# Two gated feed-forward layers around a mixer of two chunked recurrent branches

A Trainium2 kernel in Tile, and a series of changes to it. Each change is traced through the code, then its result is given.

`ffn1` and `ffn2` run the feed-forward layers on TensorE with weights and activations split into high and low float32r parts, and `middle` runs the mixer between them. `middle` walks `schedule()` over 16 steps (two segments of `NJ` = 8), and each `REGULAR` pass mixes actions of step `it` with `operands+` and `inverses+` of the next step and `new_b++` and `new_a++` of the one after. TensorE writes PSUM tiles of the pools `mm`, `mx` and `ch`, ScalarE and VectorE move them to SBUF, and DMAs on the sync queue load weights and carry scratch to DRAM. Tiles of one tag share that tag's slots, and the framework derives waits from the reads and writes of tiles.

## The inputs

The reference program's inputs, by name, type and shape:

~~~text
x: float32 [1, 1024, 1024]
meta_tokens: float32 [16, 1024]
ffn1_norm: float32 [1, 1024]
ffn1_w_gu: float32 [1, 1024, 5632]
ffn1_w_down: float32 [1, 2816, 1024]
mix_norm: float32 [1, 1024]
w_in: float32 [1, 1024, 9520]
a_conv_w: float32 [1, 4, 3072]
a_log_rate: float32 [1, 8]
a_dt_bias: float32 [1, 8]
a_out_norm: float32 [1, 128]
b_shift_mu: float32 [1, 3360]
b_w0: float32 [1, 1024]
b_w_up: float32 [1, 64, 1024]
b_a0: float32 [1, 1024]
b_a_up: float32 [1, 64, 1024]
b_g_up: float32 [1, 160, 1024]
b_k_k: float32 [1, 1024]
b_k_a: float32 [1, 1024]
b_r_k: float32 [1, 16, 64]
b_ln_gain: float32 [1, 1024]
b_ln_bias: float32 [1, 1024]
w_out: float32 [1, 1024, 1024]
ffn2_norm: float32 [1, 1024]
ffn2_w_gu: float32 [1, 1024, 5632]
ffn2_w_down: float32 [1, 2816, 1024]
final_norm: float32 [1024]
~~~

## The kernel

This version passes the check below. Parts that the changes do not touch are left out, as marked.

~~~python
import math
from contextlib import ExitStack
import numpy as np
import concourse.bass as bass
import concourse.tile as tile
from concourse import mybir
F32 = mybir.dt.float32
F32R = mybir.dt.float32r
AF = mybir.ActivationFunctionType
ALU = mybir.AluOpType
P = 128
D = 1024
KD = D // P
NMETA = 16
SEQ = 1024
T = NMETA + SEQ
DFF = 2816
NF = DFF // P
GROUPS = [6, 6, 5, 5]
SEGS = [(512, 528, 16), (0, 512, 0)]
ROW = lambda n: -(-n // 64) * 64
FULL = 512
CB = 64
NCB = FULL // CB
CA = 128
NCA = FULL // CA
NPAIR = NCB // 2
NT = NCB + NCA
NBLK = 4 * NT
HS = (slice(0, 64), slice(64, 128))
EO = (slice(0, NCB, 2), slice(1, NCB, 2))
CDEC = math.exp(-0.5)
EPS = 1e-6
NJ = 8
WB = 2
AHEAD = 1
S1 = 3
HK = KD // 2
HF = NF // 2
NTMP = 8
PK = {}
# ... lines 42 to 47 left out
NPK = _c
CK = {}
# ... lines 50 to 54 left out
NCK = _c
NSB = CK["rsA"][0]
def shape_constants():
    c = np.zeros((P, NCK), np.float32)
    def put(name, a):
        o, w = CK[name]
        c[: a.shape[0], o : o + w] = a
# ... lines 62 to 76 left out
    put("rsB", np.tile(rs, (P, 1)))
# ... lines 78 to 80 left out
    put("rsA", np.tile(rs, (P, 1)))
# ... lines 82 to 89 left out
def build(tc, nc, a):
    ctx = ExitStack()
    with ctx:
# ... lines 93 to 95 left out
        pad = ctx.enter_context(tc.tile_pool(name="pad", bufs=1, side="right"))
        nc.vector.memset(pad.tile([P, 24], F32, name="pad"), 0.0)
        const = ctx.enter_context(tc.tile_pool(name="const", bufs=1))
        wp = ctx.enter_context(tc.tile_pool(name="wp", bufs=2))
        dram = ctx.enter_context(tc.tile_pool(name="dram", bufs=1, space=bass.MemoryType.DRAM))
# ... lines 101 to 103 left out
        ones = const.tile([P, P], F32, name="ones")
        nc.gpsimd.dma_start(ones, a["ck"][:, :P])
        g.pk = const.tile([P, NPK], F32, name="pk")
        nc.gpsimd.dma_start(g.pk, a["pk"])
        def pv(n):
            o, w = PK[n]
            return g.pk[:, o : o + w]
# ... lines 111 to 116 left out
        hdr = [dram.tile([KD, P, sn], F32, name=f"hdr{s}") for s, (_, sn, _) in enumerate(SEGS)]
        mdr = [dram.tile([NJ, P, FULL], F32, name=f"mdr{s}") for s in range(2)]
        g.hdr, g.mdr = hdr, mdr
        g.sdr = dram.tile([NJ, P, P + CB], F32, name="sdr")
        g.gdr = [dram.tile([NJ, FULL], F32, name=f"gdr{s}") for s in range(2)]
        g.rdr = dram.tile([P, FULL], F32, name="rdr")
        g.h2dr = dram.tile([KD, P, FULL], F32, name="h2dr")
        g.h3dr = dram.tile([KD, P, FULL], F32, name="h3dr")
        g.hid = dram.tile([NF, P, T], F32, name="hid")
# ... lines 126 to 129 left out
def split(g, src, hi, lo, eng=None, hi_eng=None):
    if hi_eng:
        hi_eng.tensor_copy(hi, src)
    else:
        g.nc.scalar.activation(hi, src, AF.Copy)
    (eng or g.nc.vector).tensor_tensor(lo, src, hi.bitcast(F32), op=ALU.subtract)
LORA = (56, 57, 58)
USES = {"segment": LORA, "new_b": (48, 40, 32), "new_a": (8, 0, 16), "gates": (24, 59, 67)}
def schedule():
    last = 2 * NJ - 1
    yield "segment", 0
    for it in range(2):
        for act in FIRST[it].split():
            yield act, it
    for it in range(last + 1):
        order = {NJ - 2: BEFORE_SWITCH, NJ - 1: SWITCH, last - 1: LAST_BUT_ONE, last: FINAL}.get(it, REGULAR)
        for act in order.split():
            if act == "segment":
                yield act, 1
            else:
                yield act.rstrip("+"), it + act.count("+")
FIRST = "new_b new_a operands inverses", "new_b new_a"
REGULAR = "merge_blocks transitions merge_a operands+ inverses+ chains gates finish new_b++ new_a++"
BEFORE_SWITCH = "merge_blocks transitions merge_a operands+ inverses+ chains gates finish gates+ segment new_b++ new_a++"
SWITCH = "merge_blocks transitions merge_a operands+ inverses+ chains finish new_b++ new_a++"
LAST_BUT_ONE = "merge_blocks transitions merge_a operands+ inverses+ chains gates finish"
FINAL = "gates merge_blocks transitions merge_a chains fill finish"
def weight_order():
    def down_order(n):
        f = 0
        for G in GROUPS:
            for _ in range(2 if f + G == NF else 1):
                for m in range(KD):
                    yield f"wdn{n}", (m, slice(None), slice(f, f + G)), G
            f += G
    def tiles(cts, j=0):
        for ct in cts:
            yield "win", (ct + j % NJ,), KD
    yield from down_order(1)
    for act, it in schedule():
        yield from tiles(USES.get(act, ()), 0 if act == "segment" else it)
    for _ in range(2):
        for m in range(KD):
            yield "wout", (m,), KD
    yield None
    yield from down_order(2)
def fetchw(g):
    if not g.worder[g.wfetched]:
        del g.worder[g.wfetched]
    name, idx, kk = g.worder[g.wfetched]
    g.wfetched += 1
    raw = g.wp.tile([P, KD, P], F32, name="wraw", tag="wraw", bufs=2)
    g.nc.sync.dma_start(raw[:, :kk, :], g.a[name][idx])
    w = g.wp.tile([P, 2, KD, P], F32R, name="w", tag="w", bufs=WB)
    split(g, raw[:, :kk, :], w[:, 0, :kk, :], w[:, 1, :kk, :])
    g.wready.append((name, idx, w))
def loadw(g, name, *idx):
    while g.wfetched < min(g.wused + 1 + AHEAD, len(g.worder)) and g.worder[g.wfetched]:
        fetchw(g)
    g.wused += 1
    n, i, w = g.wready.pop(0)
    assert (n, i) == (name, idx)
    return w
def main_banks(g, w, n, banks=6):
    g.mmctx.close()
    g.mmw = w
    pool = lambda name, bufs: g.mmctx.enter_context(
        g.tc.tile_pool(name=name, bufs=bufs, space=bass.MemoryType.PSUM, reuse_waits="tile"))
    g.mm = pool("mm", n)
    g.mx = pool("mx", banks - n * w)
def mm_tile(g, name, n=512, first=256):
    t = g.mm.tile([P, 512 * g.mmw], F32, name=name, tag="mm")
    o = 512 - first if n > 512 else 0
    return t[:, o : o + n]
def mm3(g, ps, w, kk, rhs):
    n = 3 * kk
    i = 0
    for k in range(kk):
        hi, lo = rhs(k)
        for l, r in ((w[:, 0, k, :], hi), (w[:, 0, k, :], lo), (w[:, 1, k, :], hi)):
            g.nc.tensor.matmul(ps, lhsT=l, rhs=r, start=i == 0, stop=i == n - 1)
            i += 1
class Rms:
    def __init__(self, g, sq, n, add_on=None):
        self.g, self.sq, self.n, self.acc, self.k = g, sq, n, None, 0
        self.eng = add_on or g.nc.vector
    def square(self, src):
        t = self.sq()
        self.g.nc.scalar.activation(t[:, : self.n], src, AF.Square)
        return t
    def add(self, src):
        t = self.square(src)
        if self.acc is not None:
            nxt = self.sq()
            self.eng.tensor_tensor(nxt[:, : self.n], self.acc[:, : self.n], t[:, : self.n], op=ALU.add)
            t = nxt
        self.acc = t
    def finish(self, out, last=None):
        g, nc = self.g, self.g.nc
        ts = [self.acc] + ([] if last is None else [self.square(last)])
        for c0, cn in halves(self.n):
            ps = g.mx.tile([P, 512], F32, name="nps", tag="mx")
            for i, t in enumerate(ts):
                nc.tensor.matmul(ps[:, :cn], lhsT=g.C("ones"), rhs=t[:, c0 : c0 + cn],
                                 start=i == 0, stop=i == len(ts) - 1)
            nc.scalar.activation(out[:, c0 : c0 + cn], ps[:, :cn], AF.Ln, bias=g.V("eps"), scale=1.0 / D)
        nc.scalar.activation(out[:, : self.n], out[:, : self.n], AF.Exp, scale=-0.5)
def ga_tile(g, n, name):
    return g.ga.tile([P, n], F32, name=name, tag="ga", bufs=6)
def rstd(g, src, n, on_pe):
    nc = g.nc
    new = lambda: ga_tile(g, n, "nsq")
    if not on_pe:
# ... lines 243 to 245 left out
        rs = g.ga.tile([P, n], F32, name="nrs", tag="nrs")
        r.finish(rs)
        return rs
    ps = [g.mx.tile([P, 512], F32, name="nps", tag="mx")[:, :cn] for _, cn in halves(n)]
# ... lines 250 to 259 left out
def first_half(g, hs, gname, n, b, on_pe):
    src = lambda k: hs[k][:, :n]
    rs = rstd(g, src, n, on_pe)
    yield
    for k in range(KD):
        g.nc.vector.scalar_tensor_tensor(src(k), src(k), g.V(gname, k), rs, op0=ALU.mult, op1=ALU.mult)
        bk = b["21" if k >= HK else "11"][:, k % HK]
        split(g, src(k), bk[:, 0, :], bk[:, 1, :])
    yield
# ... lines 269 to 273 left out
    def put(name, k, x):
        split(g, x, b[name][:, k, 0, :], b[name][:, k, 1, :])
# ... lines 276 to 297 left out
def whole(g, which, p, gu, *ws):
    w = {}
    a = g.wp.tile([P, KD, P], F32, name="wraw", tag="wraw", bufs=2)
    c = g.wx.tile([P, KD, P], F32, name="wrx", tag="wrx")
# ... lines 302 to 314 left out
def quarters(g, which, p, gu, sums=None, slot=0):
    nc = g.nc
    w = {}
    def put(i, src, *names):
        t = g.wq[i][:, :, : src.shape[1], :]
        split(g, src, t[:, 0], t[:, 1])
        for i, n in enumerate(names):
            w[n] = t[:, :, i * HK : (i + 1) * HK]
    a = g.wp.tile([P, KD, P], F32, name="wraw", tag="wraw", bufs=2)
# ... lines 324 to 327 left out
    c = g.wx.tile([P, KD, P], F32, name="wrx", tag="wrx")
# ... lines 329 to 342 left out
def weight_tiles(g):
    new = lambda pool, name, k: pool.tile([P, 2, k, P], F32R, name=name, tag=name)
    g.wq = [g.wp.tile([P, 2, KD, P], F32R, name="w", tag="w", bufs=WB) for _ in range(2)]
    g.wq += [new(g.wx, "w22", HK), new(g.wx, "w22b", HK), new(g.wx, "w24", KD)]
def gate_up(g, which, n, w, b):
    nc = g.nc
    units = [(p, gu) for p in range(HF) for gu in range(2)]
    def product(l, r):
        ps = mm_tile(g, "pg", n)
        for c0, cn in halves(n):
            i = 0
            for k in range(HK):
                for x, y in ((0, 0), (0, 1), (1, 0)):
                    nc.tensor.matmul(ps[:, c0 : c0 + cn], lhsT=l[:, x, k, :], rhs=r[:, k, y, c0 : c0 + cn],
                                     start=i == 0, stop=i == 3 * HK - 1)
                    i += 1
        return ps
    def add(o, x, y):
        nc.vector.tensor_tensor(o, x, y, op=ALU.add)
    def first_two(w):
        p1 = product(w["11"], b["11"])
        p2 = product(w["12"], b["21"])
        c12, c11 = ga_tile(g, n, "c12"), ga_tile(g, n, "c11")
        nc.scalar.activation(c12, p1, AF.Copy)
        add(c11, c12, p2)
        return w, c12, c11
    def plain(l1, r1, l2, r2):
        ps = mm_tile(g, "pg", n)
        for c0, cn in halves(n):
            i = 0
            for l, r in ((l1, r1), (l2, r2)):
                for k in range(HK):
                    for x, y in ((0, 0), (0, 1), (1, 0)):
                        nc.tensor.matmul(ps[:, c0 : c0 + cn], lhsT=l[:, x, k, :], rhs=r[:, k, y, c0 : c0 + cn],
                                         start=i == 0, stop=i == 6 * HK - 1)
                        i += 1
        return ps
    def store(x, p, h):
        nc.sync.dma_start(g.hid[p + HF * (h // 2)][:, h % 2 * n : (h % 2 + 1) * n], x)
# ... lines 382 to 410 left out
    tile = lambda name: sp.tile([P, n], F32, name=name, tag="gs", bufs=6)
# ... lines 412 to 444 left out
class Hidden:
    AHEAD = 3
    def __init__(self, g, pool, tot):
        self.g, self.pool, self.tot, self.raws, self.first = g, pool, tot, [], None
    def tile(self, pool, dtype, name, tag, bufs, parts=()):
        t = pool.tile([P, *parts, ROW(self.tot)], dtype, name=name, tag=tag, bufs=bufs)
        return t[:, :, : self.tot] if parts else t[:, : self.tot]
    def load(self, f):
        raw = self.tile(self.pool, F32, "hr", "hr", self.AHEAD)
        self.g.nc.sync.dma_start(raw, self.g.hid[f][:, : self.tot])
        self.raws.append(raw)
    def put(self, hd):
        raw = self.raws.pop(0)
        split(self.g, raw, hd[:, 0, :], hd[:, 1, :])
        return hd
    def ahead(self):
        for f in range(self.AHEAD):
            self.load(f)
        yield
        yield
        fetchw(self.g)
        yield
        yield
        self.first = self.put(self.tile(self.pool, F32R, "hd0", "hd0", 1, [2]))
        yield
        yield
    def tiles(self, sp, f0, G, bufs):
        hid = []
        for f in range(f0, f0 + G):
            if f >= self.AHEAD:
                self.load(f)
            hid.append(self.put(self.tile(sp, F32R, "hd", "hd", bufs, [2])) if f else self.first)
        return hid
# ... lines 478 to 512 left out
def ffn1(g):
    tc, nc = g.tc, g.nc
    n = T // 2
    with ExitStack() as ctx:
        right = ExitStack()
        bp = right.enter_context(tc.tile_pool(name="f1b", bufs=1, side="right", reuse_waits="tile"))
        b = {x: bp.tile([P, HK, 2, ROW(n)], F32R, name=f"b{x}")[:, :, :, :n]
             for x in ("t1", "t4", "22", "t3", "t2", "21", "11")}
        b["12"] = b["t4"]
        g.wx = right.enter_context(tc.tile_pool(name="wx", bufs=1, side="right", reuse_waits="tile"))
        g.ga = right.enter_context(tc.tile_pool(name="ga", bufs=1, side="right", reuse_waits="tile"))
        with tc.tile_pool(name="f1n", bufs=1, reuse_waits="tile") as sp:
            hs = [sp.tile([P, T], F32, name=f"h{k}") for k in range(KD)]
# ... lines 526 to 542 left out
        hidden = Hidden(g, ctx.enter_context(tc.tile_pool(name="f1d", bufs=1, reuse_waits="tile")), T)
        with tc.tile_pool(name="gs", bufs=1, reuse_waits="tile") as sp:
# ... lines 545 to 547 left out
        sp = ctx.enter_context(tc.tile_pool(name="f1", bufs=1, reuse_waits="tile"))
        hs = [sp.tile([P, T], F32, name=f"h{k}") for k in range(KD)]
# ... lines 550 to 552 left out
        def before_last():
            g.upctx = ExitStack()
            cp = g.upctx.enter_context(tc.tile_pool(name="ckp", bufs=1, side="right", reuse_waits="tile"))
            g.ck = cp.tile([P, NSB - P + 32], F32, name="ck")[:, : NSB - P]
            nc.sync.dma_start(g.ck, g.a["ck"][:, P:NSB])
            g.up = g.upctx.enter_context(tc.tile_pool(name="up", bufs=1, side="right", reuse_waits="tile"))
            g.un = xctx.enter_context(tc.tile_pool(name="un", bufs=1, side="right", reuse_waits="tile"))
# ... lines 560 to 563 left out
            hooks.rms = [Rms(g, lambda: g.un.tile([P, 528], F32, name="nsq", tag="nsq", bufs=4), n)
                         for _, n, _ in SEGS]
            hooks.todo = []
        def after_block(s, m):
# ... lines 568 to 571 left out
            if m == KD - 1:
                rs = g.un.tile([P, 528], F32, name="nrs", tag="nrs", bufs=2)
# ... lines 574 to 579 left out
            if s == 1:
                k, rs = hooks.todo.pop(0)
                t = g.un.tile([P, 528], F32, name="nt", tag="nt", bufs=3)
# ... lines 583 to 587 left out
def ffn2(g):
# ... lines 589 to 591 left out
    with ExitStack() as ctx:
        right = ExitStack()
        bp = ctx.enter_context(tc.tile_pool(name="f2b", bufs=1, reuse_waits="tile"))
        b = {x: bp.tile([P, HK, 2, n], F32R, name=f"b{x}") for x in ("11", "21")}
        g.ga = ctx.enter_context(tc.tile_pool(name="ga", bufs=1, reuse_waits="tile"))
        with tc.tile_pool(name="f2n", bufs=1, reuse_waits="tile") as sp:
            hs = [sp.tile([P, SEQ], F32, name=f"hh{k}") for k in range(KD)]
# ... lines 599 to 606 left out
            bp = right.enter_context(tc.tile_pool(name="f2c", bufs=1, side="right", reuse_waits="tile"))
            b.update({x: bp.tile([P, HK, 2, n], F32R, name=f"b{x}") for x in ("t1", "t4", "22", "t3", "t2")})
            g.wx = right.enter_context(tc.tile_pool(name="wx", bufs=1, side="right", reuse_waits="tile"))
# ... lines 610 to 618 left out
        hidden = Hidden(g, ctx.enter_context(tc.tile_pool(name="f2d", bufs=1, reuse_waits="tile")), SEQ)
        with tc.tile_pool(name="gs", bufs=1, reuse_waits="tile") as sp:
            gu.send((hidden.ahead(), sp))
        right.close()
        sp = ctx.enter_context(tc.tile_pool(name="f2", bufs=1, reuse_waits="tile"))
        hs = [sp.tile([P, SEQ], F32, name=f"hh{k}") for k in range(KD)]
# ... lines 625 to 629 left out
        big = lambda name: sp.tile([P, 4, n], F32, name=name, tag="hd", bufs=8)
# ... lines 631 to 652 left out
def middle(g):
    tc, nc = g.tc, g.nc
    g.mmctx.close()
    with ExitStack() as ctx:
        g.ch = ctx.enter_context(tc.tile_pool(name="ch", bufs=2, space=bass.MemoryType.PSUM, reuse_waits="tile"))
        ctx.callback(g.mmctx.close)
        ep = lambda name, bufs=1: ctx.enter_context(tc.tile_pool(name=name, bufs=bufs, reuse_waits="tile"))
# ... lines 660 to 662 left out
        g.carB = ms.tile([P, 27], F32, name="carB")
        g.carA = ms.tile([P, 24, 3], F32, name="carA")
        g.nrate = ms.tile([P, 1], F32, name="nrate")
        nc.scalar.activation(g.nrate[64:72], g.V("lr")[64:72], AF.Exp)
        nc.vector.tensor_scalar(g.nrate[64:72], g.nrate[64:72], -1.0, None, op0=ALU.mult)
        g.Y = [ms.tile([P, NT, P], F32, name=f"Y{i}") for i in range(2)]
        g.XA = ms.tile([CB, NCA, 2, 2, 16], F32, name="XA")
        g.Ub = ms.tile([115, 32, 32], F32, name="Ub")
        g.mt = ms.tile([P, NCB, P], F32, name="mt")
        for t in (*g.Y, g.XA, g.Ub, g.mt):
            nc.gpsimd.memset(t, 0.0)
        g.bkpm = ms.tile([P, 2, 64], F32, name="bkpm")
        nc.gpsimd.memset(g.bkpm, 0.0)
        g.bkm = ms.tile([P, 64], F32, name="bkm")
        nc.gpsimd.memset(g.bkm, 0.0)
        g.upz = ms.tile([P, 4, P], F32R, name="upz")
        nc.gpsimd.memset(g.upz.bitcast(F32), 0.0)
        g.uvm = [ms.tile([64, P], F32, name=f"uvm{i}") for i in range(2)]
# ... lines 681 to 686 left out
        for act, it in schedule():
# ... lines 688 to 691 left out
            else:
                ACTIONS[act](g, steps[it])
def fill(g, q):
    nc = g.nc
    def add(m):
        ho = tmp_tile(g, "ho")[:, :FULL]
        nc.sync.dma_start(ho, g.hdr[0][m][:, SEGS[0][2] :])
        return ho
    for m, ho in wout(g, merged(g, 0, range(NJ)), add):
        nc.sync.dma_start(g.h2dr[m], ho)
    g.mg = merged(g, 1, range(NJ - 1))
def tmp_tile(g, name, w=528):
    return g.st.tile([P, w], F32, name=name, tag="tmp", bufs=NTMP)
def ch3(ap, c):
    return ap.rearrange("p (a b) -> p a b", b=c)
def segment(g, s):
    nc = g.nc
    t0, n, off = SEGS[s]
# ... lines 710 to 722 left out
def u_tile(g, src):
    n = src.shape[-1]
    uk = g.up.tile([P, 2, ROW(528)], F32R, name="uk", tag="uk", bufs=8)[:, :, 528 - n : 528]
    split(g, src, uk[:, 0, :], uk[:, 1, :])
    return uk
def merged(g, s, js):
    mg = []
    for j in js:
        mr = tmp_tile(g, "mr")
        g.nc.sync.dma_start(mr[:, :FULL], g.mdr[s][j])
        mg.append(u_tile(g, mr[:, :FULL]))
    return mg
def wout(g, mg, add):
    for m in range(KD):
        ho = add(m)
        w = loadw(g, "wout", m)
        ps = mm_tile(g, "pwo")
        mm3(g, ps, w, KD, lambda k: (mg[k][:, 0, :FULL], mg[k][:, 1, :FULL]))
        g.nc.vector.tensor_tensor(ho, ps, ho, op=ALU.add)
        yield m, ho
def proj(g, c, ct, full=False):
    w = loadw(g, "win", ct)
    lo, n = (c.off, FULL) if full else (0, c.n)
    ps = mm_tile(g, "pp", n, FULL // 2 + c.off)
    for c0, cn in halves(n, FULL // 2 + c.off):
        sl = slice(lo + c0, lo + c0 + cn)
        mm3(g, ps[:, c0 : c0 + cn], w, KD, lambda k: (c.u[k][:, 0, sl], c.u[k][:, 1, sl]))
    return ps
def shifted(g, c, ct, i, name, tag="tmp"):
    nc, n = g.nc, c.n
    ps = proj(g, c, ct)
    o = g.st.tile([P, 531], F32, name=name, tag=tag, bufs=NTMP if tag == "tmp" else 1)
# ... lines 755 to 764 left out
def sigm(nc, e, src, **kw):
    nc.scalar.activation(e, src, AF.Exp, **kw)
    nc.scalar.activation(e, e, AF.Ln, bias=1.0)
    nc.scalar.activation(e, e, AF.Exp, scale=-1.0)
def lora(g, c):
# ... lines 770 to 774 left out
    c.ws, c.as_ = [g.st.tile([P, 528], F32R, name=x, tag=x)[:, :n] for x in ("ws", "as")]
# ... lines 776 to 780 left out
    c.gd = g.st.tile([P, 2, FULL], F32R, name="gds", tag="gds")
# ... lines 782 to 796 left out
    c.g3 = g.st.tile([P, FULL], F32R, name="g3", tag="g3")
# ... lines 798 to 803 left out
    tk = g.st.tile([P, NCA, 24], F32, name="tk", tag="tk", bufs=2)
    ps = g.mx.tile([P, 512], F32, name="tkp", tag="mx")
# ... lines 806 to 812 left out
    if c.s == 0:
        tkm = g.st.tile([16, 24], F32, name="tkm", tag="tkm")
        ps = g.mx.tile([P, 512], F32, name="tkp2", tag="mx")
# ... lines 816 to 819 left out
        c.c3m = g.st.tile([72, 16], F32, name="c3m", tag="c3m")
        nc.vector.tensor_copy(c.c3m[64:72], c3[64:72, 0:16])
def halves(n, first=256):
    return [(0, first), (first, n - first)] if n > 512 else [(0, n)]
def colsum_rsqrt(g, lhsT, sq, out, n, scale, eps, bias=None, pool="mx"):
    nc = g.nc
    for c0, cn in halves(n):
        ps = getattr(g, pool).tile([P, 512], F32, name="cs", tag=pool)
        nc.tensor.matmul(ps[:, :cn], lhsT=lhsT, rhs=sq[:, c0 : c0 + cn], start=True, stop=True)
        nc.scalar.activation(out[:, c0 : c0 + cn], ps[:, :cn], AF.Ln, bias=eps, scale=scale)
    if bias is None:
        nc.scalar.activation(out[:, :n], out[:, :n], AF.Exp, scale=-0.5)
    else:
        nc.scalar.activation(out[:, :n], out[:, :n], AF.Exp, scale=-0.5, bias=bias)
def tok(i, h):
    return h ^ (i & 1)
def key(i, h):
    return 1 - tok(i, h)
def run(g, pool, name, *kinds):
    ps, out, used = {}, [], [0, 0]
    for f in kinds:
        ds = [f(i, 0)[2] ^ f(i, 0)[3] for i in range(2)]
        at = []
        for d in ds:
            if d not in ps:
                ps[d] = pool.tile([P, 512], F32, name=name, tag=pool.name)
            at.append(used[d])
            used[d] += NCB // 2 * CB
        for i in range(NCB):
            e, c0 = ds[i & 1], at[i & 1] + i // 2 * CB
            for h in range(2):
                l, r, src, dst = f(i, h)
                assert src ^ dst == e
                g.nc.tensor.matmul(ps[e][HS[dst], c0 : c0 + CB], lhsT=l, rhs=r, start=True, stop=True)
        out.append([(ch3(ps[d][:, c0 : c0 + NCB // 2 * CB], CB), cs) for d, c0, cs in zip(ds, at, EO)])
    return out
def upw_load(g, name, it):
    if it < 2 * NJ:
        raw = g.st.tile([P, 2, P], F32, name=name, tag=name)
        g.nc.sync.dma_start(raw, g.a[name][it % NJ])
        g.upw[name, it] = raw
def upw_next(g, name, it):
    return g.upw.pop((name, it))
def new_b(g, it):
# ... lines 864 to 869 left out
    fs = slice(off, off + FULL)
    tmp = lambda name, w=528: tmp_tile(g, name, w)
    raw = upw_next(g, "upwa", it)
    up = g.upz
    nc.scalar.activation(up[:, 0:2, :], raw[:, 0:2, :], AF.Copy)
    for i, sl in enumerate(HS):
        nc.vector.tensor_tensor(up[sl, 2 + i, :], raw[sl, i, :], up[sl, i, :].bitcast(F32), op=ALU.subtract)
    upw_load(g, "upwa", it + 1)
    Ls, sw, av = tmp("Ls"), tmp("sw"), tmp("av")
    for c0, cn in halves(n):
        pw = g.mx.tile([P, 512], F32, name="pw", tag="mx")
        cs = slice(c0, c0 + cn)
        nc.tensor.matmul(pw[:, :cn], lhsT=up[:, 0, :], rhs=c.ws[:, cs], start=True, stop=False)
        nc.tensor.matmul(pw[:, :cn], lhsT=up[:, 2, :], rhs=c.ws[:, cs], start=False, stop=True)
        nc.scalar.activation(sw[:, c0 : c0 + cn], pw[:, :cn], AF.Exp, scale=-1.0, bias=V("w0", j))
        pa = g.mx.tile([P, 512], F32, name="pa", tag="mx")
        nc.tensor.matmul(pa[:, :cn], lhsT=up[:, 1, :], rhs=c.as_[:, cs], start=True, stop=False)
        nc.tensor.matmul(pa[:, :cn], lhsT=up[:, 3, :], rhs=c.as_[:, cs], start=False, stop=True)
        nc.scalar.activation(av[:, c0 : c0 + cn], pa[:, :cn], AF.Exp, scale=-1.0, bias=V("a0", j))
    for x in (sw, av):
        nc.scalar.activation(x[:, :n], x[:, :n], AF.Ln, bias=1.0)
# ... lines 891 to 893 left out
    EN = sw
    nc.scalar.activation(EN[:, :n], Ls[:, :n], AF.Exp, scale=CDEC)
    ELx = tmp("ELx", 520).rearrange("p (c t) -> p c t", t=CB + 1)
    nc.gpsimd.memset(ELx[:, :, 0:1], 1.0)
    nc.scalar.activation(ELx[:, :, 1:], ch3(Ls[:, fs], CB), AF.Exp, scale=-CDEC)
    gam = q.gam = st.tile([P, NCB], F32, name="gam", tag="gam", bufs=2)
    nc.gpsimd.tensor_copy(gam.unsqueeze(2), ELx[:, :, CB : CB + 1])
    if meta:
        elm = q.elm = st.tile([P, 17], F32, name="elm", tag="elm", bufs=2)
# ... lines 903 to 905 left out
    Vs = q.Vs = st.tile([P, NCB, CB], F32, name="Vs", tag="Vs", bufs=2)
# ... lines 907 to 910 left out
    if meta:
        ps = g.mx.tile([P, 512], F32, name="vbm", tag="mx")
# ... lines 913 to 923 left out
    BK = q.BK = st.tile([P, NCB, 2, CB], F32, name="BK", tag="BK")
# ... lines 925 to 927 left out
    AR = q.AR = st.tile([P, NCB, 2, CB], F32, name="AR", tag="AR", bufs=2)
    nc.vector.tensor_tensor(AR[:, :, 0, :], ch3(kkn[:, fs], CB), ELx[:, :, 0:CB], op=ALU.mult)
    if meta:
        arm = q.arm = st.tile([P, 16], F32, name="arm", tag="arm", bufs=2)
# ... lines 932 to 935 left out
    bv = q.bv = st.tile([P, FULL], F32, name="bv", tag="bv", bufs=2)
    nc.vector.scalar_tensor_tensor(bv, r[:, fs], V("rk", j), k[:, fs], op0=ALU.mult, op1=ALU.mult)
    ps = g.mx.tile([P, 512], F32, name="bon", tag="mx")
# ... lines 939 to 941 left out
def new_a(g, q):
# ... lines 943 to 945 left out
    kq = q.kq = st.tile([P, 2, 528], F32, name="kq", tag="kq", bufs=2)
# ... lines 947 to 969 left out
    Va = q.Va = st.tile([P, NCA, P], F32, name="Va", tag="Va", bufs=2)
    ps = g.mx.tile([P, 512], F32, name="vap", tag="mx")
# ... lines 972 to 974 left out
    if meta:
        vkm = q.vkm = st.tile([16, 2, P], F32, name="vkm", tag="vkm", bufs=2)
        ps = g.mx.tile([P, 512], F32, name="vmp", tag="mx")
        nc.tensor.matmul(ps[:16, 0:P], lhsT=acc[:, 0:16], rhs=g.C("ident"), start=True, stop=True)
        nc.scalar.activation(vkm[:, 0, :], ps[:16, 0:P], AF.Copy)
def operands(g, q):
# ... lines 981 to 985 left out
    LT = q.LT = st.tile([P, NCB, 2, P], F32, name="LT", tag="LT", bufs=2)
    for c4 in range(0, NCB, 4):
        ps = [g.mx.tile([P, 512], F32, name="grb", tag="mx") for _ in range(2)]
# ... lines 989 to 996 left out
    if meta:
        nc.vector.tensor_copy(g.bkpm[0:64, 0, :], g.bkm[0:64, :])
        nc.vector.tensor_copy(g.bkpm[64:128, 1, :], g.bkm[64:128, :])
        ps = g.mx.tile([P, 512], F32, name="gbm", tag="mx")
        for h in range(2):
            nc.tensor.matmul(ps[:64, h * 16 : h * 16 + 16], lhsT=g.bkpm[:, h, :], rhs=q.arm, start=True, stop=True)
        ltm = q.ltm = st.tile([64, 2, 16], F32, name="ltm", tag="ltm", bufs=2)
# ... lines 1004 to 1006 left out
    E = ch3(tmp("E", 512), CA)
    E2 = ch3(tmp("E2", 512), CA)
    kts = st.tile([P, NCA], F32, name="kts", tag="kts")
# ... lines 1010 to 1020 left out
    egl = q.egl = st.tile([P, NCA], F32, name="egl", tag="egl", bufs=2)
    nc.gpsimd.tensor_copy(egl.unsqueeze(2), ch3(eg, CA)[:, :, CA - 1 : CA])
    nc.gpsimd.tensor_tensor(E2, E, c.tk[:, :, 16 + j : 17 + j].to_broadcast([P, NCA, CA]), op=ALU.mult)
    attn = q.attn = st.tile([P, NCA, CA], F32, name="attn", tag="attn", bufs=2)
    UA = q.UA = st.tile([P, NCA, CA], F32, name="UA", tag="UA", bufs=1)
    for b in range(2):
        ps = g.mx.tile([P, 512], F32, name="gra", tag="mx")
        for c2 in range(2):
            i = 2 * b + c2
            tsl = slice(off + i * CA, off + (i + 1) * CA)
            nc.tensor.matmul(ps[:, c2 * 256 : c2 * 256 + 256], lhsT=kq[:, 0, tsl], rhs=kq[:, :, tsl],
                             start=True, stop=True)
        pv = ps.rearrange("p (c k t) -> p c k t", c=2, k=2)
        nc.vector.tensor_tensor(UA[:, 2 * b : 2 * b + 2, :], pv[:, :, 0, :], E2[:, 2 * b : 2 * b + 2, :], op=ALU.mult)
        nc.vector.tensor_tensor(attn[:, 2 * b : 2 * b + 2, :], pv[:, :, 1, :], E[:, 2 * b : 2 * b + 2, :], op=ALU.mult)
    if meta:
        gm = g.mx.tile([P, 512], F32, name="gm", tag="mx")
        selh = g.C("ident")[64:72, 64 + j : 65 + j].to_broadcast([8, P])
        nc.tensor.matmul(gm[:16, :16], lhsT=selh[:, :16], rhs=c.c3m[64:72], start=True, stop=True)
        em = q.em = st.tile([16, 3, 16], F32, name="em", tag="em", bufs=2)
# ... lines 1041 to 1046 left out
        gm2 = g.mx.tile([P, 512], F32, name="gm2", tag="mx")
# ... lines 1048 to 1051 left out
    BKt = q.BKt = st.tile([P, NCB, 2, CB], F32, name="BKt", tag="BKt")
    ident = g.C("ident")
    ps = [g.mx.tile([P, 512], F32, name="bkt", tag="mx") for _ in range(2)]
    for i in range(NCB):
        for d in range(2):
            for h in range(2):
                nc.tensor.matmul(ps[d][HS[h ^ d], i * CB : (i + 1) * CB], lhsT=BK[HS[h], i, d ^ (i & 1)],
                                 rhs=ident[HS[h], HS[h]], start=True, stop=True)
    for d in range(2):
        nc.scalar.activation(BKt[:, :, d], ch3(ps[d], CB), AF.Copy)
    Vs = q.Vs
    rh = q.rh = st.tile([P, NCB, 2, CB], F32, name="rh", tag="rh")
    def va(i, h):
        k = key(i, h)
        return LT[HS[k], i, 1 - (i & 1), :CB], Vs[HS[k], i], k, 1 - k
    def vr(i, h):
        k = key(i, h)
        return Vs[HS[k], i], LT[HS[k], i, 1 - (i & 1), CB:], k, h
    def vb(i, h):
        k = key(i, h)
        return BKt[HS[k], i, 1 - (i & 1)], Vs[HS[k], i], k, h
    yb = q.yb = st.tile([P, FULL], F32, name="yb", tag="yb", bufs=2)
    vbk = q.vbk = st.tile([P, NCB, CB], F32, name="vbk", tag="vbk", bufs=2)
    pa, pr = run(g, g.mx, "vp", lambda i, h: (AR[HS[h], i, 0, :], ident[HS[h], HS[h]], h, tok(i, h)), vr)
    for ps, cs in pa:
        nc.scalar.activation(rh[:, cs, 0], ps, AF.Copy)
    for ps, cs in pr:
        nc.scalar.activation(ch3(yb, CB)[:, cs], ps, AF.Copy)
    for ps, cs in run(g, g.mx, "vp", va)[0]:
        nc.scalar.activation(rh[:, cs, 1], ps, AF.Copy)
    for ps, cs in run(g, g.mx, "vp", vb)[0]:
        nc.scalar.activation(vbk[:, cs], ps, AF.Copy)
    if meta:
        btm = q.btm = st.tile([64, P], F32, name="btm", tag="btm", bufs=2)
        ps = g.mx.tile([P, 512], F32, name="btp", tag="mx")
        nc.tensor.matmul(ps[:64, 0:P], lhsT=g.bkm, rhs=g.C("ident"), start=True, stop=True)
        nc.scalar.activation(btm, ps[:64, 0:P], AF.Copy)
    ktl = q.ktl = st.tile([P, NCA, P], F32, name="ktl", tag="ktl", bufs=2)
    ps = g.mx.tile([P, 512], F32, name="ktp", tag="mx")
    for i in range(NCA):
        nc.tensor.transpose(ps[:, i * P : (i + 1) * P], kq[:, 0, off + i * CA : off + (i + 1) * CA], g.C("ident"))
    nc.vector.tensor_tensor(ktl, ch3(ps, P), kts.unsqueeze(2).to_broadcast([P, NCA, P]), op=ALU.mult)
    if meta:
        vkm = q.vkm
        ps = g.mx.tile([P, 512], F32, name="vmp", tag="mx")
        nc.tensor.matmul(ps[:16, 0:P], lhsT=kq[:, 0, 0:16], rhs=g.C("ident"), start=True, stop=True)
        nc.scalar.activation(vkm[:, 1, :], ps[:16, 0:P], AF.Identity, scale=em[:, 1, 0:1])
    nc.vector.tensor_tensor(kq[:, :, fs], kq[:, :, fs], eg.unsqueeze(1).to_broadcast([P, 2, FULL]), op=ALU.mult)
    SA = q.SA = st.tile([P, P], F32, name="SA", tag="SA", bufs=2)
    SB = q.SB = st.tile([P, CB], F32, name="SB", tag="SB", bufs=2)
    if not meta:
        nc.sync.dma_start(SA, g.sdr[j][:, :P])
        nc.sync.dma_start(SB, g.sdr[j][:, P:])
def inverse_inputs(g, q):
    nc = g.nc
    scr = g.dram.tile([NBLK, 32, 32], F32, name="scr", tag="scr", bufs=2)
    sv = scr.rearrange("(t b) r c -> b r t c", b=4)
    for b in range(4):
        sl, lo = slice(32 * b, 32 * b + 32), 32 * (b % 2)
        for e, cs in enumerate(EO):
            nc.sync.dma_start(sv[b][:, cs], q.LT[sl, cs, e, lo : lo + 32])
    for b in range(4):
        sl = slice(32 * b, 32 * b + 32)
        nc.sync.dma_start(sv[b][:, NCB:], q.UA[sl, :, 32 * b : 32 * b + 32])
    if q.s == 0:
        scm = g.dram.tile([3, 16, 16], F32, name="scm", tag="scm", bufs=2)
        nc.sync.dma_start(scm[0:2].rearrange("t r c -> r t c"), q.ltm[32:48])
        nc.sync.dma_start(scm[2], q.em[:, 2, :])
    for par in range(2):
        nc.sync.dma_start(g.Ub[64 * par : 64 * par + NBLK], scr)
        if q.s == 0:
            nc.sync.dma_start(g.Ub[64 * par + NBLK : 64 * par + NBLK + 3, 0:16, 0:16], scm)
def inverses(g, q):
    nc, st = g.nc, g.st
    meta = q.s == 0
    U = g.Ub
    npt = 115
    nblk = NBLK + 3 * meta
    scX = g.dram.tile([NBLK, 32, 2, 16], F32, name="scX", tag="scX", bufs=2)
    scY = g.dram.tile([NBLK + 3, 16, 2, 32], F32, name="scY", tag="scY", bufs=2)
    X = st.tile([115, 32, 16], F32, name="Xb", tag="Xb")
    Yt = st.tile([115, 16, 32], F32, name="Yt", tag="Yt")
    tmb = st.tile([115, 144], F32, name="tb", tag="tb")
# ... lines 1135 to 1149 left out
    Y, XA = g.Y[q.it % 2], g.XA
    Xc = q.Xc = st.tile([P, 12, 2, 16], F32, name="Xc", tag="Xb")
# ... lines 1152 to 1158 left out
    if meta:
        ym = q.ym = st.tile([48, 3, 16], F32, name="ym", tag="ym", bufs=2)
# ... lines 1161 to 1163 left out
def merge_blocks(g, q):
    nc, st = g.nc, g.st
    LT, UA, Xc, XA = q.LT, q.UA, q.Xc, g.XA
    Y = g.Y[q.it % 2]
    T1 = st.tile([P, NT, 32], F32, name="T1", tag="Yt")
    nat = lambda ap: ap.rearrange("p r c -> p c r")
    ps = g.ch.tile([P, 512], F32, name="iv1", tag="ch")
# ... lines 1171 to 1177 left out
    ps2 = g.ch.tile([P, 512], F32, name="iv2", tag="ch")
# ... lines 1179 to 1183 left out
    for i in range(NCA):
        nc.tensor.matmul(ps2[32:64, i * 32 : i * 32 + 32], lhsT=Y[32:64, NCB + i, 32:64], rhs=T1[32:64, NCB + i],
                         start=True, stop=True)
    nc.scalar.activation(Y[0:32, :, 32:64], ch3(ps2[0:32, 0:384], 32), AF.Copy)
    nc.vector.tensor_copy(Y[64:96, :, 96:128], ch3(ps2[64:96, 0:384], 32))
    nc.vector.tensor_copy(XA[32:64, :, 0, :, :], ps2[32:64, 0 : NCA * 32].rearrange("p (t c r) -> p t r c", r=2, c=16))
def merge_a(g, q):
    nc, st, UA, XA = g.nc, g.st, q.UA, g.XA
    Y = g.Y[q.it % 2]
    ps3 = g.ch.tile([P, 512], F32, name="iv3", tag="ch")
    T64 = st.tile([P, NCA, 64], F32, name="T64", tag="Yt")
    for i in range(NCA):
        nc.tensor.matmul(ps3[64:128, i * 64 : i * 64 + 64], lhsT=UA[0:64, i, 64:128],
                         rhs=XA[:, i].rearrange("p b r c -> p b c r"), start=True, stop=True)
    nc.scalar.activation(T64[64:128], ch3(ps3[64:128, 0:256], 64), AF.Copy)
    ps4 = g.ch.tile([P, 512], F32, name="iv4", tag="ch")
    for i in range(NCA):
        nc.tensor.matmul(ps4[0:64, i * 64 : i * 64 + 64], lhsT=T64[64:128, i], rhs=Y[64:128, NCB + i, 64:128],
                         start=True, stop=True)
    nc.vector.tensor_copy(Y[0:64, NCB:, 64:128], ch3(ps4[0:64, 0:256], 64))
def transitions(g, q):
    nc, st = g.nc, g.st
    Y = g.Y[q.it % 2]
    AR, LT, BKt = q.AR, q.LT, q.BKt
    vbk, yb = q.vbk, ch3(q.yb, CB)
    x = st.tile([P, NCB, 2, CB], F32, name="xav", tag="xav")
    for cs in EO:
        ps = g.ch.tile([P, 512], F32, name="xp", tag="ch")
        for n, i in enumerate(range(cs.start, NCB, 2)):
            for hp in HS:
                nc.tensor.matmul(ps[hp, n * P : n * P + P], lhsT=Y[hp, i, hp],
                                 rhs=q.rh[hp, i].rearrange("p a b -> p (a b)"), start=True, stop=True)
        nc.scalar.activation(x[:, cs], ps.rearrange("p (c x b) -> p c x b", x=2, b=CB), AF.Copy)
    def by_tok(l, r):
        def f(i, h):
            t = tok(i, h)
            return l(HS[t], i), r(HS[t], i), t, h
        return f
    bt = lambda r, i: BKt[r, i, i & 1]
    br = lambda r, i: LT[r, i, i & 1, CB:]
    pm, pr = run(g, g.ch, "mp", by_tok(lambda r, i: x[r, i, 0], bt), by_tok(lambda r, i: x[r, i, 0], br))
    for ps, cs in pm:
        for hp in HS:
            nc.vector.tensor_tensor(g.mt[hp, cs, hp], ps[hp], g.C("ident")[hp, hp].unsqueeze(1).to_broadcast([CB, NCB // 2, CB]),
                                    op=ALU.add)
    for ps, cs in pr:
        nc.vector.tensor_tensor(AR[:, cs, 1, :], ps, AR[:, cs, 1, :], op=ALU.add)
    pn, py = run(g, g.ch, "np", by_tok(bt, lambda r, i: x[r, i, 1]), by_tok(lambda r, i: x[r, i, 1], br))
    for ps, cs in pn:
        nc.vector.tensor_tensor(vbk[:, cs], ps, vbk[:, cs], op=ALU.add)
    nc.vector.tensor_tensor(vbk, vbk, q.gam.unsqueeze(2).to_broadcast([P, NCB, CB]), op=ALU.mult)
    for ps, cs in py:
        nc.vector.tensor_tensor(yb[:, cs], ps, yb[:, cs], op=ALU.add)
def chains(g, q):
    nc, st, c, j = g.nc, g.st, q.c, q.j
    meta = q.s == 0
    Y = g.Y[q.it % 2]
    S, SB = q.SA, q.SB
# ... lines 1242 to 1244 left out
    pt = lambda name: g.ch.tile([P, 512], F32, name=name, tag="ch")
    if meta:
# ... lines 1247 to 1250 left out
        rhm = st.tile([48, P], F32, name="rhm", tag="rhA", bufs=1)
        nc.vector.tensor_copy(rhm[32:48], ps[32:48, :P])
        ps = pt("bm2")
        for h in range(2):
            nc.tensor.matmul(ps[32:48, hs(h)], lhsT=ym[32:48, h, :], rhs=rhm[32:48, hs(h)], start=True, stop=True)
        nc.scalar.activation(uvm[32:48, :], ps[32:48, :P], AF.Copy)
        ps = pt("bm3")
        for h in range(2):
# ... lines 1259 to 1263 left out
        vnm = st.tile([16, P], F32, name="vnm", tag="rhA", bufs=1)
# ... lines 1265 to 1269 left out
    def chunk_a(i):
# ... lines 1271 to 1273 left out
        rh = st.tile([P, P], F32, name="rhA", tag="rhA", bufs=1)
# ... lines 1275 to 1277 left out
        vn = st.tile([P, P], F32, name="vn", tag="vn", bufs=2)
# ... lines 1279 to 1286 left out
    SBs = st.tile([P, NCB + 1, CB], F32, name="SBs", tag="SBs")
    nc.gpsimd.tensor_copy(SBs[:, 0], SB)
    for i in range(NCB):
        ps = pt("b1")
        nc.tensor.matmul(ps[:, :CB], lhsT=g.mt[:, i], rhs=SBs[:, i], start=True, stop=True)
        nc.vector.scalar_tensor_tensor(SBs[:, i + 1], ps[:, :CB], q.gam[:, i : i + 1], q.vbk[:, i],
                                       op0=ALU.mult, op1=ALU.add)
        if i % 2 == 0:
            chunk_a(i // 2)
    ps = pt("bq")
    for i in range(NCB):
        for hp in HS:
            nc.tensor.matmul(ps[hp, i * CB : (i + 1) * CB], lhsT=SBs[hp, i], rhs=q.AR[hp, i, 1, :],
                             start=True, stop=True)
    nc.vector.tensor_tensor(q.yb, ps, q.yb, op=ALU.add)
    if meta:
        nc.sync.dma_start(g.sdr[j][:, :P], S)
        nc.sync.dma_start(g.sdr[j][:, P:], SBs[:, NCB])
def gates(g, q):
    nc, st, c, j = g.nc, g.st, q.c, q.j
    raw = upw_next(g, "upg", q.it)
    up = st.tile([P, 3, P], F32R, name="ug", tag="ug")
    split(g, raw[:, 0, :], up[:, 0, :], up[:, 1, :])
    nc.scalar.activation(up[:, 2, :], raw[:, 1, :], AF.Copy)
    u3 = up[64:96, 2, :]
    nc.vector.tensor_tensor(u3, raw[64:96, 1, :], u3.bitcast(F32), op=ALU.subtract)
    upw_load(g, "upg", q.it + 1)
    pz = proj(g, c, 24 + j, True)
    zg = q.zg = st.tile([P, FULL], F32, name="zg", tag="zg")
    sigm(nc, zg, pz, scale=-1.0)
    nc.vector.tensor_tensor(zg, pz, zg, op=ALU.mult)
    pga = proj(g, c, 59 + j, True)
    gs = st.tile([P, FULL], F32, name="gs", tag="ro")
    sigm(nc, gs, pga, scale=-1.0)
    nc.vector.tensor_tensor(zg, zg, gs, op=ALU.mult)
    pgb = proj(g, c, 67 + j, True)
    gg = q.gg = st.tile([P, FULL], F32, name="gg", tag="gg")
    sigm(nc, gg, pgb, scale=-1.0)
    ps = mm_tile(g, "gat")
    for i, (l, r) in enumerate(((up[:, 0, :], c.gd[:, 0, :]), (up[:, 0, :], c.gd[:, 1, :]),
                                (up[:, 1, :], c.gd[:, 0, :]), (up[:, 2, :], c.g3))):
        nc.tensor.matmul(ps, lhsT=l, rhs=r, start=i == 0, stop=i == 3)
    nc.vector.tensor_tensor(gg, ps, gg, op=ALU.mult)
def finish(g, q):
    nc, st, V, j = g.nc, g.st, g.V, q.j
    oa, yb, zg, gg = q.oa, q.yb, q.zg, q.gg
    sq = q.Va.rearrange("p c m -> p (c m)")
    ro = st.tile([P, FULL], F32, name="ro", tag="ro")
    nc.scalar.activation(sq, oa, AF.Square)
    colsum_rsqrt(g, g.C("ones"), sq, ro, FULL, 1.0 / P, V("eps"), pool="ch")
    nc.vector.tensor_tensor(oa, oa, ro, op=ALU.mult)
    nc.vector.scalar_tensor_tensor(oa, oa, V("aog"), zg, op0=ALU.mult, op1=ALU.mult)
    sq = q.AR[:, 0:4].rearrange("p c y m -> p (c y m)")
    rg = st.tile([P, FULL], F32, name="rg", tag="ro")
    nc.scalar.activation(sq, yb, AF.Square)
    colsum_rsqrt(g, g.C("bd"), sq, rg, FULL, 1.0 / 64, V("gneps"), pool="ch")
    nc.vector.scalar_tensor_tensor(yb, yb, V("lng", j), rg, op0=ALU.mult, op1=ALU.mult)
    nc.vector.scalar_tensor_tensor(yb, yb, V("lnb", j), q.bv, op0=ALU.add, op1=ALU.add)
    nc.vector.tensor_tensor(yb, yb, gg, op=ALU.mult)
    nc.vector.tensor_tensor(yb, yb, oa, op=ALU.add)
    if q.it + 1 < 2 * NJ:
        nc.sync.dma_start(g.mdr[q.s][j], yb)
    else:
        g.mg.append(u_tile(g, yb))
ACTIONS = {"new_a": new_a, "operands": operands, "inverses": inverses, "merge_blocks": merge_blocks, "transitions": transitions,
           "merge_a": merge_a,
           "chains": chains,
           "gates": gates, "finish": finish, "fill": fill}
def layout(inp):
    f = lambda n: np.asarray(inp[n])
    A = np.ascontiguousarray
# ... lines 1358 to 1361 left out
    def gu(w):
        return A(w.reshape(KD, P, 2, NF, P).transpose(3, 2, 1, 0, 4))
    def down(w):
        return A(w.reshape(NF, P, KD, P).transpose(2, 1, 0, 3))
# ... lines 1366 to 1380 left out
    def put(name, v, w=None):
        o, ww = PK[name]
        v = np.asarray(v)
        pk[: v.shape[0], o : o + ww] = v
# ... lines 1385 to 1414 left out
def kernel(**inputs):
# ... lines 1416 to 1420 left out
    a = {k: nc.dram_tensor(f"in_{k}", v.shape, mybir.dt.from_np(v.dtype), kind="ExternalInput").ap()
         for k, v in arrays.items()}
    a["out"] = nc.dram_tensor("out_0_dram", (KD, P, SEQ), F32, kind="ExternalOutput").ap()
# ... lines 1424 to 1429 left out
~~~

## The check

Each version is built for the chip and then run in the instruction-level simulator with its race detector on. The run must end, and the outputs must be finite and agree with the reference within bounds. A version can fail by a data race (a PSUM bank conflict among them), a semaphore race, a deadlock, NaN or inf, wrong values, a read of memory that it has not written, or a refusal by the build. The simulator fills memory that was never written with NaN and refuses most reads of bytes that still belong to an earlier tile. Tile gives a tile its slot at its first write; tiles of one tag take their slots in the order in which the code first writes them, while other ready work may be reordered; a deadlock over slots is found when the kernel is built.

## Change 1, to the kernel above

~~~diff
--- before.py
+++ after.py
@@ -1049,7 +1049,7 @@
         nc.vector.tensor_tensor(em[:, 0, :], em[:, 0, :], gm2[:16, :16], op=ALU.mult)
         nc.vector.tensor_scalar(em[:, 2, :], em[:, 0, :], c.tkm[:, 16 + j : 17 + j], None, op0=ALU.mult)
     inverse_inputs(g, q)
-    BKt = q.BKt = st.tile([P, NCB, 2, CB], F32, name="BKt", tag="BKt")
+    BKt = q.BKt = st.tile([P, NCB, 2, CB], F32, name="BKt", tag="BKt", bufs=2)
     ident = g.C("ident")
     ps = [g.mx.tile([P, 512], F32, name="bkt", tag="mx") for _ in range(2)]
     for i in range(NCB):
@@ -1064,23 +1064,9 @@
     def va(i, h):
         k = key(i, h)
         return LT[HS[k], i, 1 - (i & 1), :CB], Vs[HS[k], i], k, 1 - k
-    def vr(i, h):
-        k = key(i, h)
-        return Vs[HS[k], i], LT[HS[k], i, 1 - (i & 1), CB:], k, h
-    def vb(i, h):
-        k = key(i, h)
-        return BKt[HS[k], i, 1 - (i & 1)], Vs[HS[k], i], k, h
-    yb = q.yb = st.tile([P, FULL], F32, name="yb", tag="yb", bufs=2)
-    vbk = q.vbk = st.tile([P, NCB, CB], F32, name="vbk", tag="vbk", bufs=2)
-    pa, pr = run(g, g.mx, "vp", lambda i, h: (AR[HS[h], i, 0, :], ident[HS[h], HS[h]], h, tok(i, h)), vr)
-    for ps, cs in pa:
-        nc.scalar.activation(rh[:, cs, 0], ps, AF.Copy)
-    for ps, cs in pr:
-        nc.scalar.activation(ch3(yb, CB)[:, cs], ps, AF.Copy)
-    for ps, cs in run(g, g.mx, "vp", va)[0]:
-        nc.scalar.activation(rh[:, cs, 1], ps, AF.Copy)
-    for ps, cs in run(g, g.mx, "vp", vb)[0]:
-        nc.scalar.activation(vbk[:, cs], ps, AF.Copy)
+    for x, f in ((0, lambda i, h: (AR[HS[h], i, 0, :], ident[HS[h], HS[h]], h, tok(i, h))), (1, va)):
+        for ps, cs in run(g, g.mx, "vp", f)[0]:
+            nc.scalar.activation(rh[:, cs, x], ps, AF.Copy)
     if meta:
         btm = q.btm = st.tile([64, P], F32, name="btm", tag="btm", bufs=2)
         ps = g.mx.tile([P, 512], F32, name="btp", tag="mx")
@@ -1204,8 +1190,9 @@
 def transitions(g, q):
     nc, st = g.nc, g.st
     Y = g.Y[q.it % 2]
-    AR, LT, BKt = q.AR, q.LT, q.BKt
-    vbk, yb = q.vbk, ch3(q.yb, CB)
+    AR, LT, BKt, Vs = q.AR, q.LT, q.BKt, q.Vs
+    yb = q.yb = st.tile([P, FULL], F32, name="yb", tag="yb")
+    vbk = q.vbk = st.tile([P, NCB, CB], F32, name="vbk", tag="vbk")
     x = st.tile([P, NCB, 2, CB], F32, name="xav", tag="xav")
     for cs in EO:
         ps = g.ch.tile([P, 512], F32, name="xp", tag="ch")
@@ -1221,19 +1208,30 @@
         return f
     bt = lambda r, i: BKt[r, i, i & 1]
     br = lambda r, i: LT[r, i, i & 1, CB:]
-    pm, pr = run(g, g.ch, "mp", by_tok(lambda r, i: x[r, i, 0], bt), by_tok(lambda r, i: x[r, i, 0], br))
+    pm, pr = run(g, g.mx, "mp", by_tok(lambda r, i: x[r, i, 0], bt), by_tok(lambda r, i: x[r, i, 0], br))
     for ps, cs in pm:
         for hp in HS:
             nc.vector.tensor_tensor(g.mt[hp, cs, hp], ps[hp], g.C("ident")[hp, hp].unsqueeze(1).to_broadcast([CB, NCB // 2, CB]),
                                     op=ALU.add)
     for ps, cs in pr:
         nc.vector.tensor_tensor(AR[:, cs, 1, :], ps, AR[:, cs, 1, :], op=ALU.add)
-    pn, py = run(g, g.ch, "np", by_tok(bt, lambda r, i: x[r, i, 1]), by_tok(lambda r, i: x[r, i, 1], br))
-    for ps, cs in pn:
-        nc.vector.tensor_tensor(vbk[:, cs], ps, vbk[:, cs], op=ALU.add)
-    nc.vector.tensor_tensor(vbk, vbk, q.gam.unsqueeze(2).to_broadcast([P, NCB, CB]), op=ALU.mult)
-    for ps, cs in py:
-        nc.vector.tensor_tensor(yb[:, cs], ps, yb[:, cs], op=ALU.add)
+    pv = [g.ch.tile([P, 512], F32, name="np", tag="ch") for _ in EO]
+    def add(first, r, prods):
+        for i in range(NCB):
+            for h in range(2):
+                t = r(i, h)
+                for n, (l, m) in enumerate(prods):
+                    o = (i // 2 + n * NCB // 2) * CB
+                    nc.tensor.matmul(pv[i & 1][HS[h], o : o + CB], lhsT=l(HS[t], i), rhs=m(HS[t], i),
+                                     start=first and i < 2 and not n, stop=not first)
+    add(True, key, ((lambda r, i: BKt[r, i, 1 - (i & 1)], lambda r, i: Vs[r, i]),
+                    (lambda r, i: Vs[r, i], lambda r, i: LT[r, i, 1 - (i & 1), CB:])))
+    add(False, tok, ((bt, lambda r, i: x[r, i, 1]), (lambda r, i: x[r, i, 1], br)))
+    for ps, cs in zip(pv, EO):
+        nc.vector.tensor_tensor(vbk[:, cs], ch3(ps[:, :256], CB), q.gam[:, cs].unsqueeze(2).to_broadcast([P, NCB // 2, CB]),
+                                op=ALU.mult)
+    for ps, cs in zip(pv, EO):
+        nc.scalar.activation(ch3(yb, CB)[:, cs], ch3(ps[:, 256:], CB), AF.Copy)
 def chains(g, q):
     nc, st, c, j = g.nc, g.st, q.c, q.j
     meta = q.s == 0
@@ -1336,7 +1334,7 @@
     colsum_rsqrt(g, g.C("ones"), sq, ro, FULL, 1.0 / P, V("eps"), pool="ch")
     nc.vector.tensor_tensor(oa, oa, ro, op=ALU.mult)
     nc.vector.scalar_tensor_tensor(oa, oa, V("aog"), zg, op0=ALU.mult, op1=ALU.mult)
-    sq = q.AR[:, 0:4].rearrange("p c y m -> p (c y m)")
+    sq = q.BKt[:, 0:4].rearrange("p c y m -> p (c y m)")
     rg = st.tile([P, FULL], F32, name="rg", tag="ro")
     nc.scalar.activation(sq, yb, AF.Square)
     colsum_rsqrt(g, g.C("bd"), sq, rg, FULL, 1.0 / 64, V("gneps"), pool="ch")
~~~

The change moves two of the `Vs` products, `vr` and `vb`, from `operands` into `transitions`, accumulating them in two shared PSUM tiles, and alters buffer counts and the scratch in `finish`. Two things are to be checked: whether the `start` flags in `add` clear each bank and quadrant of `pv` exactly once, before any partial sum, and whether `Vs`, `BKt`, `yb` and `vbk` keep their slots until their last use.

The first `add` call runs `i` 0 to 7, `h` 0 and 1 and two products: 32 matmuls, with `start` true only for `i < 2 and not n`. That is `pv[0]` and `pv[1]`, once on `HS[0]` and once on `HS[1]`, ahead of everything else there. Each half bank is cleared once.

`transitions` reads `Vs` before `new_b++` needs its slot. `BKt` has two slots across `operands+`. `yb` and `vbk` are last read in `finish` and `chains`, before the next `transitions`. The slots hold.

The row tiles do not. `pv[0]` takes even `i`. In the first call `key(i, h)` is `1 - h`, so its `HS[0]` is written from operands on partitions 64-127; in the second `tok(i, h)` is `h`, so from partitions 0-63. Six matmuls separate the last such write (`i` = 6) from the second call's first. `x` and `BKt` were copied before the first call, so no wait on them covers `pv`. The Trainium skill (PSUM — Partial Sum Buffer) leaves ordering two row tiles on one bank and quadrant to software. These 64-column writes race.

Verdict: it fails with a data race.

Result: the version failed with a data race.

~~~text
PsumBankConflict: PSUM bank conflict (core 0): PE WRITE(np_8822) and the earlier PE WRITE(np_8822) both use PSUM bank 0, partitions 0-31, and nothing orders them: the earlier instruction is PE instruction #6444 and engine PE is only synchronized with PE instructions through #6386. PSUM collision: two Tensor Engine matmuls from different row tiles (stationary operands at SBUF partitions 64 and 0, tiling mode 64x64) write the same PSUM bank quadrant (partitions 0-63 and 0-63) without ordering. The PE array runs different row tiles of one tiling mode concurrently; on trn2 this is NRT error 1004 (PSUM_COLLISION) at 4 or more fp32 columns per matmul and silently wrong sums at 1-2 columns. Order the two with a semaphore wait, or put them on different banks. (neuron-cc's scheduler fences such pairs, in a pass concourse does not run; Tile serializes the accesses to each PSUM bank.)
[cut]
~~~

## Change 2, to the kernel above

~~~diff
--- before.py
+++ after.py
@@ -1304,13 +1304,13 @@
         nc.sync.dma_start(g.sdr[j][:, P:], SBs[:, NCB])
 def gates(g, q):
     nc, st, c, j = g.nc, g.st, q.c, q.j
-    raw = upw_next(g, "upg", q.it)
+    raw = tmp_tile(g, "ugr", 512).rearrange("p (a m) -> p a m", m=P)
+    nc.sync.dma_start(raw[:, 0:2, :], g.a["upg"][j])
     up = st.tile([P, 3, P], F32R, name="ug", tag="ug")
     split(g, raw[:, 0, :], up[:, 0, :], up[:, 1, :])
     nc.scalar.activation(up[:, 2, :], raw[:, 1, :], AF.Copy)
     u3 = up[64:96, 2, :]
     nc.vector.tensor_tensor(u3, raw[64:96, 1, :], u3.bitcast(F32), op=ALU.subtract)
-    upw_load(g, "upg", q.it + 1)
     pz = proj(g, c, 24 + j, True)
     zg = q.zg = st.tile([P, FULL], F32, name="zg", tag="zg")
     sigm(nc, zg, pz, scale=-1.0)
~~~

The change makes `gates` load its `upg` block into a `tmp` tile when it runs, replacing the tile loaded one step ahead through `upw_load`. Two things are to be checked: whether the `tmp` tag's `NTMP` slots always free one for `ugr` without waiting on later work, and whether `g.a["upg"][j]` in `raw[:, 0:2, :]` supplies the same block and every element read.

`ugr` is written by one DMA and last read by the subtraction into `u3`, before the first `proj`; `gates` writes no other `tmp` tile. Its readers need that load and the `ug` slot, which the preceding `gates` last read in its matmuls into `gat`. The printed `tmp` tiles ahead of it in the mixer (`Ls`, `sw`, `av`, `ELx`, `E`, `E2` and the `o` of `shifted`) are locals, and no printed line reads one after the action that wrote it. The releases that `ugr` needs stand earlier in the code, and it is dead before the next `tmp` tile, so the eight slots form no circle.

`upw_load` filled a `[P, 2, P]` tile from `g.a[name][it % NJ]`, the shape of `raw[:, 0:2, :]`. The reads are `raw[:, 0, :]`, `raw[:, 1, :]` and `raw[64:96, 1, :]`; the tile's columns 256-511 stay unread. For the index, `gates` asks for `24 + j`, `weight_order` lists `ct + j % NJ` with the step as its `j`, and `assert (n, i) == (name, idx)` makes them equal. So `j` is the step modulo 8 and the block is the same.

Verdict: it passes the check.

Result: the version passed the check.

## Change 3, to the kernel above

~~~diff
--- before.py
+++ after.py
@@ -869,12 +869,12 @@
     meta = q.s == 0
     fs = slice(off, off + FULL)
     tmp = lambda name, w=528: tmp_tile(g, name, w)
-    raw = upw_next(g, "upwa", it)
+    raw = tmp("upr", 512).rearrange("p (a m) -> p a m", m=P)
+    nc.sync.dma_start(raw[:, 0:2, :], g.a["upwa"][j])
     up = g.upz
     nc.scalar.activation(up[:, 0:2, :], raw[:, 0:2, :], AF.Copy)
     for i, sl in enumerate(HS):
         nc.vector.tensor_tensor(up[sl, 2 + i, :], raw[sl, i, :], up[sl, i, :].bitcast(F32), op=ALU.subtract)
-    upw_load(g, "upwa", it + 1)
     Ls, sw, av = tmp("Ls"), tmp("sw"), tmp("av")
     for c0, cn in halves(n):
         pw = g.mx.tile([P, 512], F32, name="pw", tag="mx")
~~~

The change makes `new_b` load its `upwa` block into a `tmp` tile when it runs, replacing the tile loaded one step ahead through `upw_load`. Two things are to be checked: whether `g.a["upwa"][j]` fills every element of `raw` that the writes to `g.upz` read, and whether the `tmp` tiles live in `new_b`, with `upr` added, fit `NTMP` slots without a circular wait.

`upw_load` put the same source into a `[P, 2, P]` tile, so the DMA fills `raw[:, 0:2, :]` on all 128 partitions. The activation reads exactly `raw[:, 0:2, :]`, and the subtractions read `raw[sl, i, :]` for `i` 0 and 1. Blocks 2 and 3 of the view are never read. The halves of `up[:, 2, :]` and `up[:, 3, :]` that no subtraction writes keep the zeros of the `memset` on `g.upz`. The `j` that picks the block also picks `V("w0", j)` and `V("a0", j)` for its products.

`upr` is last read in the subtraction loop, ahead of the first writes of `sw` and `av`. Between, the matmuls read `up`, `c.ws` and `c.as_`, none of tag `tmp`. Any older `tmp` tile still needed at `upr` is therefore also needed while `sw` and `av` both hold slots. The kernel above fits that in eight, so at most six are older, and `upr` uses one of the two slots left. Its readers wait only for its DMA, for one another and for earlier accesses of `g.upz`, none of which needs a later line, so no circle closes.

Verdict: it passes the check.

Result: the version passed the check.

## Change 4, to the kernel above

~~~diff
--- before.py
+++ after.py
@@ -1336,7 +1336,7 @@
     colsum_rsqrt(g, g.C("ones"), sq, ro, FULL, 1.0 / P, V("eps"), pool="ch")
     nc.vector.tensor_tensor(oa, oa, ro, op=ALU.mult)
     nc.vector.scalar_tensor_tensor(oa, oa, V("aog"), zg, op0=ALU.mult, op1=ALU.mult)
-    sq = q.AR[:, 0:4].rearrange("p c y m -> p (c y m)")
+    sq = q.BKt[:, 0:4].rearrange("p c y m -> p (c y m)")
     rg = st.tile([P, FULL], F32, name="rg", tag="ro")
     nc.scalar.activation(sq, yb, AF.Square)
     colsum_rsqrt(g, g.C("bd"), sq, rg, FULL, 1.0 / 64, V("gneps"), pool="ch")
~~~

The change makes `finish` put the squares of `yb` in the first half of `q.BKt` instead of `q.AR`. Two things are to be checked: whether `finish` can complete while the next step's `BKt`, written earlier in the code by `operands`, waits for that tag's slot, and whether every read of the old `BKt` values comes before `finish` overwrites them.

The `BKt` line names no `bufs=`, and `ep` defaults to 1, so count one slot. In `REGULAR`, `operands+` writes the next `BKt` before `chains gates finish`; that copy now waits for this step's `finish` to read `sq`. Held with it are two `bkt` tiles of `mx` and, behind them, `vbk` and `ktl`. `chains` and `finish` take PSUM from `ch`, `gates` from `mm`. Their printed SBUF tags, `rhA`, `vn`, `SBs`, `ug`, `zg`, `gg`, `ro`, `upg`, `wraw` and `w`, appear in no printed line of `operands`, and they read this step's `q` and `g.Y[q.it % 2]`. They are ready work that may pass the waiting copy, so `finish` ends and the slot moves on.

The old `BKt` is read by `vb` in its own `operands` and by `bt` in both `run` calls of `transitions`. Both stand before `finish` in the code, so the framework makes the `AF.Square` write wait for those matmuls. `q.BKt[:, 0:4]` is 4 × 2 × 64 = 512 columns, equal to `FULL`, and all are written before `colsum_rsqrt` reads them.

Verdict: it passes the check.

Result: the version passed the check.

## Change 5, to the kernel above

~~~diff
--- before.py
+++ after.py
@@ -1221,7 +1221,7 @@
         return f
     bt = lambda r, i: BKt[r, i, i & 1]
     br = lambda r, i: LT[r, i, i & 1, CB:]
-    pm, pr = run(g, g.ch, "mp", by_tok(lambda r, i: x[r, i, 0], bt), by_tok(lambda r, i: x[r, i, 0], br))
+    pm, pr = run(g, g.mx, "mp", by_tok(lambda r, i: x[r, i, 0], bt), by_tok(lambda r, i: x[r, i, 0], br))
     for ps, cs in pm:
         for hp in HS:
             nc.vector.tensor_tensor(g.mt[hp, cs, hp], ps[hp], g.C("ident")[hp, hp].unsqueeze(1).to_broadcast([CB, NCB // 2, CB]),
~~~

The change takes the PSUM tiles of the `mp` products in `transitions` from the `mx` pool instead of `ch`. Two things are to be checked: whether `mx` can hold both `mp` tiles until `g.mt` and `AR` are updated, without a circular wait with its other users, and whether the `xp` and `np` tiles left in `ch` still get their slots in order.

`run` makes one tile per value of `src ^ dst`, so `mp` needs two. Each holds two products of 4 chunks × 64 columns, 512 fp32, which is one bank by the Trainium skill (PSUM — Partial Sum Buffer). `operands` already keeps two `mx` tiles at once for `bkt`, so the pool has two. Earlier `mx` tiles come from this step's `operands`, from the previous `new_b++ new_a++` and, at a segment switch, from `lora`, and are copied out there. The `mp` matmuls read `x`, `BKt` and `LT`; the adds write this step's `AR` and `g.mt`, and `g.mt` was last read by the previous `chains`. None of this needs `operands+`, whose `grb` tiles take `mx` next, so every wait points back. `assert src ^ dst == e` keeps one row tile per half bank.

`ch` has `bufs=2`. Its order around here is `iv1`, `iv2`, two `xp`, two `np`, `iv3`, `iv4`. The copies into `x[:, cs]` empty both `xp` tiles, and `np` reads that `x`. VectorE empties `np` into `vbk` and `yb` after the `mp` adds, whose inputs are complete by then. `iv3` follows, so each slot passes on in order.

Verdict: it passes the check.

Result: the version passed the check.
